# A change to a kernel

A Trainium2 kernel in Tile for eight cores. Each change is traced through the code before it is run; then its result is given, and at the end why.

## The inputs

From the reference program:

~~~python
D_MODEL = 2048
BATCH = 1
SEQ = 256
DEPTH = 1
MLA_HEADS = 16
MLA_QK_DIM = 128
MLA_V_DIM = 128
MLA_Q_RANK = 512
MLA_KV_RANK = 256
IDX_HEADS = 16
IDX_DIM = 64
IDX_TOPK_MAX = 256
Q_BLOCK = 128
GLA_HEADS = 4
GLA_KEY_DIM = D_MODEL // 2
GLA_VAL_DIM = D_MODEL
GLA_GATE_RANK = 16
GLA_GATE_TAU = 16.0
GLA_CHUNK = 64
FFN_HIDDEN = -(-8 * D_MODEL // (3 * 256)) * 256
N_MIXERS = 2
DEEPNORM_ALPHA = (2 * DEPTH) ** 0.25
DEEPNORM_BETA = (8 * DEPTH) ** -0.25
NORM_EPS = 1e-5
kernel_name = "hybrid_dsa_gla_deepnorm"
_drawn_inputs = setup_float32
def setup_float32(seed: int = 0) -> dict:
    key = jax.random.key(0)
    ks = iter(jax.random.split(key, 64))
    def nrm(shape, scale):
        return jax.random.normal(next(ks), shape, jnp.float32) * scale
    def gain(n):
        return 1.0 + nrm((n,), 0.02)
    D, F = D_MODEL, FFN_HIDDEN
    beta = DEEPNORM_BETA
    inp = {"x": nrm((BATCH, SEQ, D), 1.0)}
    inp["l0_w_in"] = nrm((D, MLA_Q_RANK + MLA_KV_RANK + IDX_DIM + IDX_HEADS), D ** -0.5)
    inp["l0_q_norm"] = gain(MLA_Q_RANK)
    inp["l0_kv_norm"] = gain(MLA_KV_RANK)
    inp["l0_w_uq"] = nrm((MLA_Q_RANK, MLA_HEADS * MLA_QK_DIM), MLA_Q_RANK ** -0.5)
    inp["l0_w_qidx"] = nrm((MLA_Q_RANK, IDX_HEADS * IDX_DIM), MLA_Q_RANK ** -0.5)
    inp["l0_w_uk"] = nrm((MLA_HEADS, MLA_QK_DIM, MLA_KV_RANK), MLA_KV_RANK ** -0.5)
    inp["l0_w_uv"] = nrm((MLA_HEADS, MLA_KV_RANK, MLA_V_DIM), MLA_KV_RANK ** -0.5)
    inp["l0_w_out"] = nrm((MLA_HEADS * MLA_V_DIM, D), beta * (MLA_HEADS * MLA_V_DIM) ** -0.5)
    inp["l0_ln1_g"] = gain(D)
    inp["l0_ln1_b"] = nrm((D,), 0.02)
    inp["l0_ffn_gate"] = nrm((D, F), D ** -0.5)
    inp["l0_ffn_up"] = nrm((D, F), D ** -0.5)
    inp["l0_ffn_down"] = nrm((F, D), beta * F ** -0.5)
    inp["l0_ln2_g"] = gain(D)
    inp["l0_ln2_b"] = nrm((D,), 0.02)
    inp["l1_w_in"] = nrm((D, 2 * GLA_KEY_DIM + 2 * GLA_VAL_DIM + GLA_GATE_RANK), D ** -0.5)
    inp["l1_w_gk_up"] = nrm((GLA_GATE_RANK, GLA_KEY_DIM), GLA_GATE_RANK ** -0.5)
    inp["l1_b_gk"] = nrm((GLA_KEY_DIM,), 0.1)
    inp["l1_head_norm"] = gain(GLA_VAL_DIM // GLA_HEADS)
    inp["l1_w_out"] = nrm((GLA_VAL_DIM, D), beta * GLA_VAL_DIM ** -0.5)
    inp["l1_ln1_g"] = gain(D)
    inp["l1_ln1_b"] = nrm((D,), 0.02)
    inp["l1_ffn_gate"] = nrm((D, F), D ** -0.5)
    inp["l1_ffn_up"] = nrm((D, F), D ** -0.5)
    inp["l1_ffn_down"] = nrm((F, D), beta * F ** -0.5)
    inp["l1_ln2_g"] = gain(D)
    inp["l1_ln2_b"] = nrm((D,), 0.02)
    return inp
def setup_float32(seed=0):
    import zlib
    import numpy as np
    out = dict(_drawn_inputs(seed))
    spreads = {}
    factors = {'l0_q_norm': 5.219,
     'l0_kv_norm': 8.0,
     'l0_ln1_g': 2.674,
     'l0_ln1_b': 2.734,
     'l0_ln2_g': 2.791,
     'l0_ln2_b': 2.75}
    for name, (base, spread) in spreads.items():
        noise = np.random.default_rng([zlib.crc32(name.encode()), seed]).standard_normal(out[name].shape)
        drawn = base * np.exp(spread * noise) if base else spread * noise
        out[name] = __import__('jax').numpy.asarray(drawn.astype(out[name].dtype))
    for name, factor in factors.items():
        out[name] = (out[name] * factor).astype(out[name].dtype)
    return out
def setup_inputs():
    return {k: jnp.asarray(v).astype(jnp.bfloat16) for k, v in setup_float32(0).items()}
~~~

## The kernel

This version passes the check below. Parts that the changes do not touch are left out, as marked.

~~~python
from contextlib import ExitStack
import concourse.bass as bass
import concourse.masks as masks
from concourse import mybir
BF = mybir.dt.bfloat16
F32 = mybir.dt.float32
I32 = mybir.dt.int32
ACT = mybir.ActivationFunctionType
ALU = mybir.AluOpType
AX = mybir.AxisListType
ENG = mybir.EngineType
ALL = ("core_a", "core_b", "hbm")
EPS = 1e-5
ALPHA = 2.0 ** 0.25
NEG = -1.0e30
P = 106
def input_shard_spec():
    return {
        "l0_w_in": (None, ALL),
        "l0_w_uq": (None, ALL),
        "l0_w_uk": (ALL, None, None),
        "l0_w_uv": (ALL, None, None),
        "l0_w_out": (None, ALL),
        "l0_ffn_gate": (None, ALL),
        "l0_ffn_up": (None, ALL),
        "l0_ffn_down": (ALL, None),
    }
def kernel(tc, ins, outs):
    nc = tc.nc
    V, S, T, GP = nc.vector, nc.scalar, nc.tensor, nc.gpsimd
# ... lines 31 to 33 left out
    with ExitStack() as es:
# ... lines 35 to 38 left out
        def sb(shape, dt, name):
            return pool.tile(shape, dt, name=name)
        def sa(shape, dt, name):
            return pool_a.tile(shape, dt, name=name)
        def bank(name, dt=F32):
            return pp.tile([128, 512 if dt == F32 else 1024], dt, name=name, tag="bank")
        def hold(name, dt=F32):
            return pp.tile([128, 512 if dt == F32 else 1024], dt, name=name, tag="hold", bufs=4)
        ld = nc.sync.dma_start
        OWN = sb([P, 8, 64], BF, "OWN")
        G = [sb([P, 8, 256], BF, f"G{l}") for l in range(2)]
        GS = sb([128, 8, 4], F32, "GS")
        MK = sb([128, 4, 128], BF, "MK")
        O = {g: sb([128, 8, 2, n], BF, f"O{g}") for g, n in (("A", 64), ("B", 128))}
        RG = {g: sb([128, 8, 2, n], BF, f"RG{g}") for g, n in (("A", 64), ("B", 128))}
        OE = [sb([128, 8, 64], BF, f"OE{i}") for i in range(2)]
        RGE = [sb([128, 8, 66], BF, f"RGE{i}") for i in range(2)]
        SR = [sb([128, 8, 2], F32, f"SR{a}") for a in range(2)]
        RES = {g: sb([128, 8, 16], BF, f"RES{g}") for g in "EACD"}
        Y = {g: sb([128, 8, n], BF, f"Y{g}") for g, n in (("H", 256), ("C", 128), ("D", 128))}
        OU = [sb([128, 16, 128], BF, f"OU{a}") for a in range(2)]
# ... lines 60 to 68 left out
        es.enter_context(tc.manual_schedule(engines={ENG.PE, ENG.Pool, ENG.DVE, ENG.Activation, ENG.SP}))
        def bcast(dst, src, **kw):
            sem = sems.pop(0)
            inc = cc.remote_dma_broadcast_einops(dst, src, remote_sem=sem, **kw)
            cc.wait_inc(sem, inc, acquire=[dst])
# ... lines 74 to 84 left out
        idb = sb([128, 128], BF, "idb")
# ... lines 86 to 101 left out
        lnrow = sa([16, 2, 128], BF, "lnrow")
# ... lines 103 to 124 left out
        def warm(n, w=512):
            wp = bank("warm")
            for _ in range(n):
                T.matmul(wp[:, 0:w], junk[:, 0:128], junk[:, 0:w], start=True, stop=True)
        ones_f = sb([128, 128], F32, "ones_f")
# ... lines 130 to 136 left out
        tm = sa([64, 65], F32, "tm")
# ... lines 138 to 147 left out
        def x_tr(a, h):
            for j0, j1, eng in ((0, 5, V.tensor_copy), (5, 8, S.copy)):
                tp = bank("tp", BF)
                for j in range(j0, j1):
                    T.transpose(tp[:, (j - j0) * 128 : (j - j0) * 128 + 128], xv[:, a, h, j], idb[:])
                eng(
                    xT[:, h, j0:j1, a * 128 : a * 128 + 128],
                    tp[:, 0 : (j1 - j0) * 128].rearrange("p (j t) -> p j t", t=128),
                )
        def x_mm(a, h):
            for j in range(8):
                T.matmul(pj[a][:P, 0:128], wi[:, h, j], xT[:, h, j, a * 128 : a * 128 + 128], start=h == 0 and j == 0, stop=h == 1 and j == 7)
        def pay_own(a):
            pv = pj[a][:P, 0:128].rearrange("p (s t) -> p s t", t=16)
            S.mul(pay_o[:, :, 0, a], pv, gcol[:])
            V.scalar_tensor_tensor(out=pay_o[:, :, 1, a], in0=pv, scalar=gcol[:], in1=pay_o[:, :, 0, a], op0=ALU.mult, op1=ALU.subtract)
        def pay_nat(a):
            for l, eng in ((0, S.copy), (1, V.tensor_copy)):
                eng(pay[:, l, a * 128 : a * 128 + 128].rearrange("p (s t) -> p s t", t=16), pay_o[:, :, l, a])
        swp = sa([64, 64], F32, "swp")
# ... lines 168 to 173 left out
        V.tensor_reduce(out=s0[:], in_=idf[:].rearrange("p (q c) -> p c q", q=4), axis=AX.X, op=ALU.add)
# ... lines 175 to 181 left out
        V.tensor_scalar(out=pi[:, 1:2], in0=pi[:, 0:1], scalar1=15, scalar2=None, op0=ALU.bitwise_and)
        V.tensor_scalar(out=pi[:, 2:3], in0=pi[:, 0:1], scalar1=16, scalar2=None, op0=ALU.bitwise_and)
        V.tensor_scalar(out=pi[:, 3:4], in0=pi[:, 0:1], scalar1=32, scalar2=None, op0=ALU.bitwise_and)
        pf = sa([64, 4], F32, "pf")
        V.tensor_copy(pf[:], pi[:])
        V.tensor_scalar(out=pf[:, 0:1], in0=pf[:, 2:3], scalar1=-8.0, scalar2=None, op0=ALU.mult)
        V.scalar_tensor_tensor(out=pf[:, 0:1], in0=pf[:, 3:4], scalar=4.0, in1=pf[:, 0:1], op0=ALU.mult, op1=ALU.add)
        V.tensor_tensor(out=pf[:, 0:1], in0=pf[:, 0:1], in1=pf[:, 1:2], op=ALU.subtract)
# ... lines 190 to 199 left out
        V.tensor_scalar(out=wdm[:], in0=wdm[:], scalar1=pf[:, 0:1], scalar2=0.0, op0=ALU.add, op1=ALU.is_gt)
        bia = sa([64, 128], F32, "bia")
        V.tensor_scalar(out=bia[:], in0=wdm[:, bass.ds(pid_v * (-16) + 112, 128)], scalar1=NEG, scalar2=None, op0=ALU.mult)
# ... lines 203 to 219 left out
        warm(4, 128)
        stp = bank("stp")
        for a in range(2):
            T.matmul(stp[:, 2 * a : 2 * a + 2], sq[:, a * 128 : a * 128 + 128], flg[:], start=True, stop=True)
        spay = sa([128, 4], F32, "spay")
        V.tensor_copy(spay[:], stp[:, 0:4])
        V.tensor_copy(swp[:, 0:32], idf[:64, 32:64])
        V.tensor_copy(swp[:, 32:64], idf[:64, 0:32])
        c16 = sa([16, 16, 8], BF, "c16")
        V.tensor_copy(c16[:], idf[0:16, 0:16].unsqueeze(2).broadcast_to([16, 16, 8]))
        eq8 = sa([128, 8], F32, "eq8")
        V.tensor_reduce(out=eq8[:], in_=idf[:].rearrange("p (c q) -> p q c", c=16), axis=AX.X, op=ALU.add)
        bones = sb([128, 16, 8], F32, "bones")
        V.tensor_scalar(out=bones[:], in0=eq8[:].unsqueeze(1).broadcast_to([128, 16, 8]), scalar1=1.0 / 2048, scalar2=None, op0=ALU.mult)
        ide = sb([128, 130], BF, "ide")
        V.tensor_copy(ide[:, 0:128], idf[:])
        V.memset(ide[:, 128:129], 1.0)
        V.memset(ide[:, 129:130], -1.0)
        idn = sb([128, 128], BF, "idn")
        V.tensor_scalar(out=idn[:], in0=idf[:], scalar1=-1.0, scalar2=None, op0=ALU.mult)
        bcast(GS[:], spay[:], repeat="R p f -> S p R f")
        xo = sa([128, 2, 256], BF, "xo")
        lnown = sa([2, 2, 128], BF, "lnown")
        wo = sb([128, 16, 256], BF, "wo")
        wor = ins["l0_w_out"].rearrange("(h p) c -> p h c", p=128)
# ... lines 245 to 248 left out
        dr = ins["l0_ffn_down"]
        def ld_g(c0, c1, k0, k1):
            d0 = c0 - 64 if c0 >= 64 else 640 + c0
            ld(out=gu[:, k0:k1, d0 : d0 + c1 - c0], in_=gr[:, k0:k1, c0:c1])
        def ld_u(c0, c1, k0, k1):
            ld(out=gu[:, k0:k1, 704 + c0 : 704 + c1], in_=ur[:, k0:k1, c0:c1])
        def hold_g(c, k):
            GP.memset(gu[0:1, k, c : c + 1], 0.0)
        GP.memset(xo[0:1, 0, 0:1], 0.0)
        ld(out=xo[:], in_=xr[:, :, bass.ds(pid_s * 256, 256)])
        for i, n_ in enumerate(("g", "b")):
            ld(out=lnown[:, i], in_=ins[f"l0_ln1_{n_}"][bass.ds(pid_s * 256, 256)].rearrange("(j p) -> j p", p=128))
        ld(out=wuq[:, 0:4], in_=ins["l0_w_uq"][0:424].rearrange("(r p) c -> p r c", p=P))
        ld(out=wuq[0:88, 4], in_=ins["l0_w_uq"][424:512])
        uv = ins["l0_w_uv"].rearrange("h r v -> r h v")
        ld(out=wo[:, 0:8], in_=wor[:, 0:8])
        ld(out=wuv[88:106, 0], in_=uv[0:18])
        ld(out=wuv[:, 1], in_=uv[18:124])
        ld(out=wuv[:, 2], in_=uv[124:230])
        ld(out=wuv[0:26, 3], in_=uv[230:256])
        ld(out=wo[:, 8:16], in_=wor[:, 8:16])
        for k in range(0, 16, 4):
            ld_g(64, 320, k, k + 4)
            if k < 12:
                ld_u(64, 320, k, k + 4)
        wl = sa([P, 2, 4, 32], BF, "wl")
        for l in range(2):
            GP.tensor_tensor(
                out=wl[:, l],
                in0=OWN[:, 7, l * 32 : l * 32 + 32].unsqueeze(1).broadcast_to([P, 4, 32]),
                in1=hsel[:].unsqueeze(2).broadcast_to([P, 4, 32]),
                op=ALU.mult,
            )
        wuk = sa([P, 4, 2, 128], BF, "wuk")
        for hh in range(2):
            tp = bank("tpk", BF)
            for r in range(4):
                T.transpose(tp[:P, r * 128 : r * 128 + 128], wukn[:, hh, r * P : r * P + P], idb[:])
            S.copy(wuk[:, :, hh], tp[:P, 0:512].rearrange("p (r d) -> p r d", r=4))
        kx = [sa([128, 256], BF, f"kx{l}") for l in range(2)]
        def kx_mm(l):
            kxp = bank(f"kxp{l}")
            T.matmul(kxp[:, 0:256], ksel[:].rearrange("p a d -> p (a d)"), G[l][:, 7], start=True, stop=True)
            S.copy(kx[l][:], kxp[:, 0:256])
        qi = [hold("qi0"), hold("qi1")]
        for b in range(2):
            for mm in range(4):
                m = 4 * b + mm
                for l in range(2):
                    for r in range(5):
                        T.matmul(qi[b][:, mm * 32 : mm * 32 + 32], wq[:, r, m * 128 : m * 128 + 128], OWN[:, r, l * 32 : l * 32 + 32], start=mm == 0 and l == 0 and r == 0, stop=l == 1 and r == 4, skip_group_check=True)
                if m == 5:
                    kx_mm(0)
            if b == 0:
                wcp = hold("wcp")
                for l in range(2):
                    T.matmul(wcp[:, 0:4], wl[:, l].rearrange("p a t -> p (a t)"), gsel[:], start=l == 0, stop=l == 1)
            qv = qi[b][:, 0:128].rearrange("p (m t) -> p m t", m=4)
            ms = slice(4 * b, 4 * b + 4)
            V.tensor_copy(bdh[0:64, ms, 0:32], qv[0:64])
            V.tensor_copy(bdh[64:128, ms, 32:64], qv[64:128])
            for e in range(2):
                ps, cs = slice(64 * e, 64 * e + 64), slice(32 * e, 32 * e + 32)
                V.tensor_tensor(out=bdl[ps, ms, cs], in0=qv[ps], in1=bdh[ps, ms, cs], op=ALU.subtract)
        wsel = sa([128, 4, 32], F32, "wsel")
        V.tensor_tensor(
            out=wsel[:],
            in0=s0[:].unsqueeze(1).broadcast_to([128, 4, 32]),
            in1=wcp[:, 0:4].unsqueeze(2).broadcast_to([128, 4, 32]),
            op=ALU.mult,
        )
        kps, qps = [], []
        def k_mm(hh, n0, n1):
            if n0 == 0:
                kps.append(hold("kp"))
            for n in range(n0, n1):
                T.matmul(kps[hh][:, 0:256], wuk[:, n // 2, hh], G[n % 2][:, 4 + n // 2], start=n == 0, stop=n == 7)
        ss = sa([128, 2, 2], F32, "ss")
        rsd = sa([128, 2, 2], F32, "rsd")
        scq = sa([128, 2], F32, "scq")
        dg = sa([128, 2, 128], F32, "dg")
        rls, lgs = [], {}
        def lg_a(g):
            lg = lgs[g] = (hold if g == 3 else bank)("lg")
            for w_ in (bdh, bdl):
                for mm in range(2):
                    T.matmul(lg[64 * mm : 64 * mm + 64, 0:256], w_[:, 2 * g + mm], kx[0][:], start=w_ is bdh, stop=False, skip_group_check=True)
        def lg_b(g):
            lg = lgs[g]
            for mm in range(2):
                T.matmul(lg[64 * mm : 64 * mm + 64, 0:256], bdh[:, 2 * g + mm], kx[1][:], start=False, stop=True, skip_group_check=True)
            rl = sa([128, 256], F32, f"rl{g}")
            rls.append(rl)
            if g % 2 == 0:
                S.activation(rl[:], lg[:, 0:256], ACT.Relu)
            else:
                V.tensor_scalar(out=rl[:], in0=lg[:, 0:256], scalar1=0.0, scalar2=None, op0=ALU.max)
        sc = hold("sc")
        def sc_mm(g):
            for h in range(2):
                T.matmul(sc[:, h * 32 : h * 32 + 32], rls[g][:, h * 128 : h * 128 + 128], wsel[:, g], start=g == 0 and h == 0, stop=g == 3, skip_group_check=True)
        gb = sb([128, 16, 2], BF, "gb")
        lno = sb([128, 2, 2], F32, "lno")
        lna = sb([128, 2, 2], F32, "lna")
        xg = sb([128, 2, 256], F32, "xg")
        xres = sb([128, 2, 256], F32, "xres")
        nab = sb([128, 2, 6, 2], F32, "nab")
        g2b2 = sb([128, 2, 128], BF, "g2b2")
        def vecs0():
            S.copy(lno[:].rearrange("p i m -> p (i m)"), tpl[:, 32:36])
            S.mul(lna[:].rearrange("p i m -> p (i m)"), tpl[:, 32:36], ALPHA)
            S.copy(gb[:], tpl[:, 0:32].rearrange("p (i k) -> p k i", i=2))
            for m in range(2):
                S.copy(RGE[m][:, :, 64:66], gb[:].rearrange("p (r m) c -> p r m c", m=2)[:, :, m])
        def vecs1():
            for m in range(2):
                S.mul(xg[:, m], tpx[:, m * 256 : m * 256 + 256], lna[:, 0, m : m + 1])
        def vecs2():
            S.mul(xres[:], tpx[:, 0:512].rearrange("p (m t) -> p m t", m=2), ALPHA)
        V.tensor_reduce(out=ss[:].rearrange("p a c -> p (a c)"), in_=GS[:].rearrange("p r c -> p c r"), axis=AX.X, op=ALU.add)
        lg_a(0)
        kx_mm(1)
        lg_a(1)
        lg_a(2)
# ... lines 373 to 376 left out
        lg_a(3)
        lg_b(3)
        sc_mm(0)
        sc_mm(1)
        sc_mm(2)
        for a in range(2):
            S.mul(dg[:, a], idf[:], rsd[:, a, 1:2])
        S.activation(dum[:], rsd[:, 0, 0:1], ACT.Exp)
        nscq = sa([128, 2], F32, "nscq")
        GP.tensor_scalar(out=scq[:], in0=rsd[:, :, 0], scalar1=128.0 ** -0.5, scalar2=None, op0=ALU.mult)
        GP.tensor_scalar(out=nscq[:], in0=rsd[:, :, 0], scalar1=-(128.0 ** -0.5), scalar2=None, op0=ALU.mult)
        sc_mm(3)
        k_mm(0, 0, 3)
        scs = sa([128, 64], F32, "scs")
        V.tensor_copy(scs[:], sc[:, 0:64])
        wt = bank("wt")
        T.transpose(wt[0:64, 0:128], scs[:], idf[:])
        W = sa([64, 128], F32, "W")
        V.tensor_tensor(out=W[:], in0=wt[0:64, 0:128], in1=bia[:], op=ALU.add)
        k_mm(0, 3, 8)
        tpl = bank("tpl", BF)
        for i in range(2):
            T.transpose(tpl[:, i * 16 : i * 16 + 16], lnrow[:, i], idb[0:16, 0:16])
            T.transpose(tpl[:, 32 + i * 2 : 34 + i * 2], lnown[:, i], idb[0:2, 0:2])
        tpx = bank("tpx", BF)
        for m in range(2):
            for a in range(2):
                T.transpose(tpx[:, m * 256 + a * 128 : m * 256 + a * 128 + 128], xo[:, a, m * 128 : m * 128 + 128], idb[:])
        vecs0()
        vecs1()
        kr = sa([128, 2, 256], F32, "kr")
        S.copy(kr[:, 0], kps[0][:, 0:256])
        Wk = sa([64, 128], F32, "Wk")
        mx = sa([64, 64], F32, "mx")
        def tk_max(i):
            V.max(mx[:, 8 * i : 8 * i + 8], (Wk if i else W)[:])
        def tk_rep(i):
            V.match_replace(out=Wk[:], in_to_replace=mx[:, 8 * i : 8 * i + 8], in_values=(Wk if i else W)[:], imm_value=-3.0e30)
        for i in range(8):
            tk_max(i)
            if i < 7:
                tk_rep(i)
        qh = sa([128, 2, 256], BF, "qh")
        ql = sa([128, 2, 256], BF, "ql")
        kh = sa([128, 2, 256], BF, "kh")
        kl = sa([128, 2, 256], BF, "kl")
        vv = sa([128, 2, 2, 128], BF, "vv")
        e_, r_ = slice(0, 64), slice(64, 256)
        GR = {"E": (0, 64, 0, 64), "A": (64, 64, 64, 128), "B": (128, 128, 0, 256)}
        mxa, nb, su, rs, pe, tpp, pT, op = {}, {}, {}, {}, {}, {}, {}, {}
        for g, (t0, nt, pb, n) in GR.items():
            ps = slice(pb, pb + nt)
            mxa[g] = sa([128, 2], F32, f"mxa{g}")[ps]
            nb[g] = sa([128, 2], F32, f"nb{g}")[ps]
            su[g] = sa([128, 2], F32, f"su{g}")[ps]
            rs[g] = sa([128, 2], F32, f"rs{g}")[ps]
            pe[g] = sa([128, 2, n], BF, f"pe{g}")[ps]
            pT[g] = sa([128, 2, max(n // 128, 1), nt], BF, f"pT{g}")
        mone = sa([64, 2], F32, "mone")
        GP.memset(mone[:], -1.0)
        def k_scale(cs):
            n = cs.stop - cs.start
            GP.tensor_tensor(out=kr[:, :, cs], in0=kr[:, :, cs], in1=rk[:, cs].unsqueeze(1).broadcast_to([128, 2, n]), op=ALU.mult)
        def q_mm(qp, cs, hh, o0, n0=0, n1=10):
            w = cs.stop - cs.start
            for n in range(n0, n1):
                r, l = n // 2, n % 2
                T.matmul(
                    qp[:, o0 : o0 + w],
                    wuq[:, r, hh * 128 : hh * 128 + 128],
                    G[l][:, r, cs],
                    start=o0 == 0 and n == 0,
                    stop=n == 9,
                    skip_group_check=True,
                )
        def q_hi(qp, cs, hs):
            w = cs.stop - cs.start
            S.copy(qh[:, hs, cs], qp[:, 0 : (hs.stop - hs.start) * w].rearrange("p (h t) -> p h t", t=w))
        def q_fix(qp, cs, hs):
            w = cs.stop - cs.start
            for hh in range(hs.start, hs.stop):
                o0 = (hh - hs.start) * w
                T.matmul(qp[:, o0 : o0 + w], idn[:], qh[:, hh, cs], start=False, stop=True, skip_group_check=True)
        def q_lo(qp, cs, hs):
            w = cs.stop - cs.start
            S.copy(ql[:, hs, cs], qp[:, 0 : (hs.stop - hs.start) * w].rearrange("p (h t) -> p h t", t=w))
        def k_lo(cs):
            GP.tensor_tensor(out=kl[:, :, cs], in0=kr[:, :, cs], in1=kh[:, :, cs], op=ALU.subtract)
        def v_mm(a):
            vp = bank("vp")
            for r in range(4):
                T.matmul(vp[:, 0:256], G[0][:, 4 + r, a * 128 : a * 128 + 128], wuv[:, r].rearrange("p h v -> p (h v)"), start=r == 0, stop=r == 3)
            return vp
        def v_ev(a, vp):
            S.mul(vv[:, a].rearrange("p h v -> p (h v)"), vp[:, 0:256], rsd[:, a, 1:2])
        sps = {}
        def sc_hh(g):
            t0, nt, pb, n = GR[g]
            sp = hold(f"sp{g}")
            sps[g] = sp[pb : pb + nt, 0 : 2 * n].rearrange("p (h s) -> p h s", h=2)
            for hh in range(2):
                T.matmul(sps[g][:, hh], qh[:, hh, t0 : t0 + nt], kh[:, hh, 0:n], start=hh == 0, stop=False, skip_group_check=True)
        def sc_rest(g, hs=(0, 1)):
            t0, nt, pb, n = GR[g]
            for hh in hs:
                T.matmul(sps[g][:, hh], ql[:, hh, t0 : t0 + nt], kh[:, hh, 0:n], start=False, stop=False, skip_group_check=True)
                T.matmul(sps[g][:, hh], qh[:, hh, t0 : t0 + nt], kl[:, hh, 0:n], start=False, stop=False, skip_group_check=True)
                if g == "E":
                    T.matmul(sps[g][:, hh], idb[:, 0:64], cm[:], start=False, stop=hh == 1, skip_group_check=True)
        def sc_qk(g):
            sc_hh(g)
            sc_rest(g)
        def sm_max(g):
            V.tensor_reduce(out=mxa[g], in_=sps[g], axis=AX.X, op=ALU.max)
        def sm_exp(g):
            for hh in range(2):
                sm_exp1(g, hh)
        def sm_exp1(g, hh):
            t0, nt, pb, n = GR[g]
            a = t0 // 128
            if True:
                S.activation(pe[g][:, hh], sps[g][:, hh], ACT.Exp, bias=nb[g][:, hh : hh + 1], scale=scq[pb : pb + nt, a : a + 1], accum_out=su[g][:, hh : hh + 1])
        rkp = bank("rkp")
        for a in range(2):
            T.matmul(rkp[:, a * 128 : a * 128 + 128], ones_f[:], dg[:, a], start=True, stop=True)
        rk = sa([128, 256], F32, "rk")
        S.copy(rk[:], rkp[:, 0:256])
        vecs2()
        k_mm(1, 0, 8)
        S.copy(kr[:, 1], kps[1][:, 0:256])
        def k_hi(cs):
            S.copy(kh[:, :, cs], kr[:, :, cs])
        all_, h0_, h1_ = slice(0, 256), slice(0, 1), slice(1, 2)
        k_scale(e_)
        k_hi(e_)
        k_lo(e_)
        k_scale(r_)
        q0 = hold("qp")
        q_mm(q0, all_, 0, 0)
        q_hi(q0, all_, h0_)
        qe = bank("qe")
        q_mm(qe, e_, 1, 0)
        q_hi(qe, e_, h1_)
        q1 = hold("qp")
        q_mm(q1, r_, 1, 0, 0, 5)
        q_fix(q0, all_, h0_)
        q_lo(q0, all_, h0_)
        q_fix(qe, e_, h1_)
        q_lo(qe, e_, h1_)
        q_mm(q1, r_, 1, 0, 5, 10)
        k_hi(r_)
        k_lo(r_)
        q_hi(q1, r_, h1_)
        sw = bank("sw")
        T.matmul(sw[0:64, 0:64], swp[:], mx[:], start=True, stop=True)
        sc_qk("E")
        V.tensor_tensor(out=tm[:, 0:63], in0=sw[0:64, 62::-1], in1=mx[:, 0:63], op=ALU.min)
        V.tensor_tensor(out=tm[:, 63:64], in0=sw[0:64, 63:64], in1=mx[:, 63:64], op=ALU.max)
        thr = sa([64, 1], F32, "thr")
        V.tensor_reduce(out=thr[:], in_=tm[:], axis=AX.X, op=ALU.max)
        sm_max("E")
        mneg = sa([64, 128], BF, "mneg")
        V.tensor_scalar(out=mneg[:], in0=W[:], scalar1=thr[:], scalar2=NEG, op0=ALU.is_lt, op1=ALU.mult)
        V.tensor_scalar(out=nb["E"], in0=mxa["E"], scalar1=scq[0:64, 0:1], scalar2=-1.0, op0=ALU.mult, op1=ALU.mult)
        vp0 = v_mm(0)
        q_fix(q1, r_, h1_)
        q_lo(q1, r_, h1_)
        vp = v_mm(1)
        sm_exp("E")
        v_ev(0, vp0)
        v_ev(1, vp)
        bcast(MK[:], mneg[:], repeat="R (j p) s -> S (R p) j s", sizes={"j": 4})
        hold_g(768, 12)
        ld_u(64, 320, 12, 16)
        def ld_c2(i, h=True):
            k = 4 * (i % 4)
            if h:
                hold_g(384 if i < 4 else 1152, k)
            if i < 4:
                ld_g(448, 704, k, k + 4)
            else:
                ld_u(448, 704, k, k + 4)
        def sm_mask(g):
            t0, nt, pb, n = GR[g]
            a = t0 // 128
            mkv = MK[:].rearrange("p (h a) s -> p a h s", a=2)[:, a, 0 : a + 1]
            for hh in range(2):
                T.matmul(sps[g][:, hh].rearrange("p (h s) -> p h s", h=a + 1), idb[:, pb : pb + nt], mkv, start=False, stop=hh == 1, skip_group_check=True)
        def sm_nb(g):
            t0, nt, pb, n = GR[g]
            a = t0 // 128
            V.tensor_scalar(out=nb[g], in0=mxa[g], scalar1=scq[pb : pb + nt, a : a + 1], scalar2=-1.0, op0=ALU.mult, op1=ALU.mult)
        def sm_div(g, hh):
            V.reciprocal(rs[g][:, hh : hh + 1], su[g][:, hh : hh + 1])
            V.tensor_scalar(out=pe[g][:, hh], in0=pe[g][:, hh], scalar1=rs[g][:, hh : hh + 1], scalar2=None, op0=ALU.mult)
        def sm_tr(g, hh):
            t0, nt, pb, n = GR[g]
            if g == "B" or hh == 0:
                tpp[g, hh] = (hold if g == "B" else bank)("tpp", BF)
            tp = tpp[g, hh if g == "B" else 0]
            w = min(n, 128)
            ns = max(n // 128, 1)
            o0 = 0 if g == "B" else hh * nt
            for s_ in range(ns):
                T.transpose(tp[0:w, o0 + s_ * nt : o0 + s_ * nt + nt], pe[g][:, hh, s_ * 128 : s_ * 128 + w], idb[pb : pb + nt, pb : pb + nt])
        def sm_pt(g, hh, eng):
            t0, nt, pb, n = GR[g]
            w = min(n, 128)
            if g == "B":
                eng(pT[g][0:w, hh].rearrange("p s t -> p (s t)"), tpp[g, hh][0:w, 0 : n // 128 * nt])
            else:
                eng(pT[g][0:w].rearrange("p h s t -> p (h s t)"), tpp[g, 0][0:w, 0 : 2 * nt])
        def sm_pv(g, hh):
            t0, nt, pb, n = GR[g]
            w = min(n, 128)
            ns = max(n // 128, 1)
            if hh == 0:
                op[g] = bank("op")
            for s_ in range(ns):
                T.matmul(op[g][:, hh * nt : hh * nt + nt], vv[0:w, s_, hh], pT[g][0:w, hh, s_], start=s_ == 0, stop=s_ == ns - 1)
        def sm_out(g, eng):
            nt = GR[g][1]
            oa = sa([128, 2, nt], BF, f"oo{g}")
            eng(oa[:], op[g][:, 0 : 2 * nt].rearrange("p (h t) -> p h t", h=2))
            if g == "E":
                for hh in range(2):
                    bcast(OE[hh][:], oa[:, hh], repeat="R p f -> S p R f")
            else:
                bcast(O[g][:], oa[:], repeat="R p h f -> S p R h f")
        rw = sb([128, 2, 256], BF, "rw")
        r2 = sb([128, 2, 256], BF, "r2")
        mps = {}
        def w_mm(g, ms=(0, 1)):
            nt = GR[g][1]
            mps.setdefault(g, [])
            for m in ms:
                mps[g].append(bank(f"mp{m}"))
            if g == "E":
                for hh in range(2):
                    for m in range(2):
                        for r in range(8):
                            T.matmul(mps[g][m][:, 0:nt], wo[:, 2 * r + hh, m * 128 : m * 128 + 128], OE[hh][:, r], start=hh + r == 0, stop=hh == 1 and r == 7)
                return
            for m in ms:
                for h in range(16):
                    T.matmul(mps[g][m][:, 0:nt], wo[:, h, m * 128 : m * 128 + 128], O[g][:, h // 2, h % 2], start=h == 0, stop=h == 15)
        rgs = {g: sb([128, 2, GR[g][1]], BF, f"rg{g}") for g in GR}
        def rg_ev1(g, m):
            t0, nt, pb, n = GR[g]
            V.scalar_tensor_tensor(out=rgs[g][:, m], in0=mps[g][m][:, 0:nt], scalar=lno[:, 0, m : m + 1], in1=xg[:, m, t0 : t0 + nt], op0=ALU.mult, op1=ALU.add)
        def rg_send_e(m):
            bcast(RGE[m][:, :, 0:64], rgs["E"][:, m], repeat="R p f -> S p R f")
        def rg_send(g):
            bcast(RG[g][:, :, :, 0 : GR[g][1]], rgs[g][:], repeat="R p m f -> S p R m f")
        def rg_ev(g):
            for m in range(2):
                rg_ev1(g, m)
            rg_send(g)
        def rw_ev(g):
            t0, nt, pb, n = GR[g]
            for m in range(2):
                V.tensor_tensor(out=rw[:, m, t0 : t0 + nt], in0=mps[g][m][:, 0:nt], in1=xres[:, m, t0 : t0 + nt], op=ALU.add)
            S.activation(r2[:, :, t0 : t0 + nt], rw[:, :, t0 : t0 + nt], ACT.Square)
        def stats(a):
            st = bank("st")
            for c, src in ((0, rw), (1, r2)):
                for m in range(2):
                    T.matmul(st[:, c : c + 1], src[:, m, a * 128 : a * 128 + 128], ones_b[:], start=m == 0, stop=m == 1)
            sl = sb([128, 2], F32, f"sl{a}")
            V.tensor_copy(sl[:], st[:, 0:2])
            bcast(SR[a][:], sl[:], repeat="R p f -> S p R f")
        V.reciprocal(rs["E"], su["E"])
        V.tensor_tensor(out=pe["E"], in0=pe["E"], in1=rs["E"].unsqueeze(2).broadcast_to([64, 2, 64]), op=ALU.mult)
        sc_qk("A")
        sc_hh("B")
        for hh in range(2):
            sm_tr("E", hh)
        sm_pt("E", 0, S.copy)
        sc_rest("B", (0,))
        for hh in range(2):
            sm_pv("E", hh)
        sc_rest("B", (1,))
        sm_out("E", S.copy)
        hold_g(256, 0)
        ld_g(320, 448, 0, 8)
        sm_mask("A")
        sm_mask("B")
        sm_max("A")
        sm_nb("A")
        sm_exp1("A", 0)
        sm_exp1("A", 1)
        sm_max("B")
        sm_nb("B")
        sm_exp("B")
        accs = {}
        HALF = {"C": slice(0, 64), "D": slice(64, 128), "B": slice(0, 128)}
        def gate_mm(g, i, parts=(0, 1)):
            if g != "A" and parts[0] == 0:
                accs[g, i] = hold("acc")
            acc = accs[g, i] if g != "A" else accs["E", i]
            w, o0 = {"E": (66, 0), "A": (64, 132), "B": (128, 0), "C": (64, 0), "D": (64, 0)}[g]
            if (g, i) == ("E", 0):
                for m in parts:
                    for part in range(2):
                        c0 = 768 * part
                        for r in range(8):
                            T.matmul(acc[:, part * w : part * w + w], gu[:, 2 * r + m, c0 : c0 + 128], RGE[m][:, r], start=part + m + r == 0, stop=m == 1 and r == 7, skip_group_check=True)
                return
            for part in parts if i < 5 else (0,):
                c0 = 768 * part + i * 128
                for k in range(16):
                    rhs = RG["B"][:, k // 2, k % 2, HALF[g]] if g in HALF else RGE[k % 2][:, k // 2] if g == "E" else RG[g][:, k // 2, k % 2]
                    T.matmul(acc[:, o0 + part * w : o0 + part * w + w], gu[:, k, c0 : c0 + 128], rhs, start=k == 0, stop=k == 15)
        w_mm("E")
        warm(2)
        sm_div("A", 0)
        V.reciprocal(rs["A"][:, 1:2], su["A"][:, 1:2])
        rg_ev1("E", 0)
        rg_send_e(0)
        V.tensor_scalar(out=pe["A"][:, 1], in0=pe["A"][:, 1], scalar1=rs["A"][:, 1:2], scalar2=None, op0=ALU.mult)
        rg_ev1("E", 1)
        rg_send_e(1)
        for hh in range(2):
            sm_tr("A", hh)
        V.reciprocal(rs["B"], su["B"])
        sm_pt("A", 0, V.tensor_copy)
        for hh in range(2):
            V.tensor_scalar(out=pe["B"][:, hh], in0=pe["B"][:, hh], scalar1=rs["B"][:, hh : hh + 1], scalar2=None, op0=ALU.mult)
        gp2 = bank("gp2")
        T.matmul(gp2[:, 0:256], c16[:].rearrange("p a b -> p (a b)"), ln2r[:].rearrange("p i n -> p (i n)"), start=True, stop=True)
        for hh in range(2):
            sm_pv("A", hh)
        sm_out("A", S.copy)
        hold_g(256, 8)
        ld_g(320, 448, 8, 16)
        gate_mm("E", 0, (0,))
        for hh in range(2):
            sm_tr("B", hh)
        sm_pt("B", 0, V.tensor_copy)
        sm_pt("B", 1, S.copy)
        gate_mm("E", 0, (1,))
        for hh in range(2):
            sm_pv("B", hh)
        sm_out("B", S.copy)
        rw_ev("E")
        S.copy(g2b2[:], gp2[:, 0:256].rearrange("p (i n) -> p i n", i=2))
        es_a.close()
        pool_b = es.enter_context(tc.sbuf_pool(name="sbb", bufs=1, reuse_waits="tile"))
        def sc_(shape, dt, name, bufs=1):
            return pool_b.tile(shape, dt, name=name, tag=name, bufs=bufs)
# ... lines 727 to 730 left out
        def ln1(a):
            su = sc_([128, 2], F32, f"lsu{a}")
            V.tensor_reduce(out=su[:], in_=SR[a][:].rearrange("p r c -> p c r"), axis=AX.X, op=ALU.add)
            V.tensor_scalar(out=su[:], in0=su[:], scalar1=1.0 / 2048, scalar2=None, op0=ALU.mult)
            nv = sc_([128, 2], F32, f"lnv{a}")
            V.scalar_tensor_tensor(out=nv[:, 0:1], in0=su[:, 0:1], scalar=su[:, 0:1], in1=su[:, 1:2], op0=ALU.mult, op1=ALU.subtract)
            if a == 0:
                S.activation(nv[:, 0:1], nv[:, 0:1], ACT.Abs_reciprocal_sqrt, bias=epsv[:], scale=-1.0)
            else:
                V.tensor_scalar(out=nv[:, 0:1], in0=nv[:, 0:1], scalar1=-1.0, scalar2=EPS, op0=ALU.mult, op1=ALU.add)
                GP.tensor_tensor(out=nv[:, 0:1], in0=nv[:, 0:1], in1=mhalf[:], op=ALU.pow)
            V.tensor_scalar(out=nv[:, 1:2], in0=su[:, 0:1], scalar1=nv[:, 0:1], scalar2=-1.0, op0=ALU.mult, op1=ALU.mult)
            nh = sc_([128, 2], BF, f"lnh{a}")
            V.tensor_copy(nh[:], nv[:])
# ... lines 745 to 747 left out
            for c in range(2):
                V.tensor_scalar(out=d2[:, 0, c], in0=idb[:], scalar1=nv[:, c : c + 1], scalar2=None, op0=ALU.mult)
                V.tensor_scalar(out=d2[:, 1, c], in0=idb[:], scalar1=nl[:, c : c + 1], scalar2=None, op0=ALU.mult)
            return d2
        def ln1_bc(a, d2):
            bp = bank("bp")
            for l in range(2):
                T.matmul(bp[:, 0:256], ones_w[:], d2[:, l].rearrange("p c t -> p (c t)"), start=l == 0, stop=l == 1)
            bc = sc_([128, 2, 128], F32, f"bc{a}")
            S.copy(bc[:], bp[:, 0:256].rearrange("p (c t) -> p c t", c=2))
            lnb.append(bc)
        evq = []
        def gate_ev(g, i, flush=False):
            evq.append(gate_ev1(g, i))
            while len(evq) > (0 if flush else 1):
                evq.pop(0)()
# ... lines 764 to 806 left out
        def resid_send(a, xb):
            for i in range(2):
                bcast(RES["EACD"[2 * a + i]][:], xb[:, i].rearrange("p s m t -> p s (m t)"), rearrange="R p S f -> S p R f")
        ysH = sc_([128, 8, 2, 16, 8], BF, "ysH")
        ysC = sc_([128, 8, 16, 8], BF, "ysC")
        ysD = sc_([128, 8, 16, 8], BF, "ysD")
        def down(yp, ts, b0, b1, k0, k1, first, last, bb=None):
            nt = ts.stop - ts.start
            bb = b0 if bb is None else bb
# ... lines 816 to 825 left out
        def y_ev(eng, ys, yp, b0, b1):
            eng(
                ys[:, :, b0:b1].rearrange("p s b t -> p b s t"),
                yp[:, 0 : (b1 - b0) * 64].rearrange("p (b s t) -> p b s t", s=8, t=8),
            )
        def y_ev_h(eng, yp, b0, b1):
            for g in range(2):
                eng(
                    ysH[:, :, g, b0:b1].rearrange("p s b t -> p b s t"),
                    yp[:, 0 : (b1 - b0) * 128].rearrange("p (b g s t) -> p g b s t", g=2, s=8, t=8)[:, g],
                )
        def ysend(g, ys, b0, b1):
            bcast(Y[g][:, :, 8 * b0 : 8 * b1], ys[:, :, b0:b1].rearrange("p s b t -> p s (b t)"), rearrange="R p S f -> S p R f")
        YG = {"E": ("H", 0, 0, 0), "A": ("H", 128, 0, 1), "C": ("C", 0, 1, 0), "D": ("D", 0, 1, 1)}
# ... lines 840 to 846 left out
        def z_res(g):
            z = zps[g] = bank("z")
            T.matmul(z[:, 0:130], RES[g][:].rearrange("p r f -> p (r f)"), ide[:], start=True, stop=False)
        def z_mm(g):
            y, c0 = YG[g][0:2]
            for r in range(8):
                T.matmul(zps[g][:, 0:130], Y[y][:, r, c0 : c0 + 128], ide[:], start=False, stop=r == 7)
        ysum = {g: sc_([128, 128], BF, f"ysum{g}") for g in "EA"}
        def z_sum_e():
            e1 = sc_([128, 4, 128], F32, "e1")
            GP.tensor_tensor(out=e1[:], in0=Y["H"][:, 0:4, 0:128], in1=Y["H"][:, 4:8, 0:128], op=ALU.add)
            GP.tensor_tensor(out=e1[:, 0:2], in0=e1[:, 0:2], in1=e1[:, 2:4], op=ALU.add)
            GP.tensor_tensor(out=ysum["E"][:], in0=e1[:, 0], in1=e1[:, 1], op=ALU.add)
        def z_sum_a():
            a1 = sc_([128, 128], F32, "a1")
            V.tensor_reduce(out=a1[:], in_=Y["H"][:, :, 128:256].rearrange("p r f -> p f r"), axis=AX.X, op=ALU.add)
            V.tensor_copy(ysum["A"][:], a1[:])
        def z_h(g):
            z_res(g)
            T.matmul(zps[g][:, 0:130], ysum[g][:], ide[:], start=False, stop=True)
        def z_st(g):
            st = zst[g]
            if g in "CD":
                V.tensor_copy(st[:, 128:130], zps[g][:, 128:130])
            else:
                V.tensor_copy(st[:, 0:130], zps[g][:, 0:130])
            zq = sc_([128, 128], F32, f"zq{g}")
            S.activation(zq[:], zps[g][:, 0:128], ACT.Square, accum_out=st[:, 130:131])
        bo = bones[:].rearrange("p a b -> p (a b)")
        def ln2_tz(g, src, nm):
            t = tz[g] = sc_([128, 128], F32, f"tz{g}")
            V.scalar_tensor_tensor(out=t[:], in0=src, scalar=nm, in1=g2b2[:, 0], op0=ALU.add, op1=ALU.mult)
        def ln2_ea():
            mz = bank("mz")
            T.matmul(mz[:, 0:4], bo, stEA[:, :, 128:130], start=True, stop=False, skip_group_check=True)
            T.matmul(mz[:, 4:6], bo, stEA[:, :, 130], start=False, stop=True, skip_group_check=True)
            for i in range(2):
                V.scalar_tensor_tensor(out=var[:, i : i + 1], in0=mz[:, 2 * i : 2 * i + 1], scalar=mz[:, 2 * i + 1 : 2 * i + 2], in1=epsv[:], op0=ALU.mult, op1=ALU.add)
            V.tensor_tensor(out=var[:, 0:2], in0=mz[:, 4:6], in1=var[:, 0:2], op=ALU.add)
            GP.tensor_tensor(out=rst[:, 0:2], in0=var[:, 0:2], in1=mhalf[:].broadcast_to([128, 2]), op=ALU.pow)
            for i, g in enumerate("EA"):
                ln2_tz(g, zst[g][:, 0:128], mz[:, 2 * i + 1 : 2 * i + 2])
        def ln2_a(g):
            mz, mq = hold("mz"), hold("mq")
            T.matmul(mz[:, 0:2], bo, zst[g][:, 128:130], start=True, stop=True)
            T.matmul(mq[:, 0:1], bo, zst[g][:, 130:131], start=True, stop=True)
            i = "EACD".index(g)
            V.scalar_tensor_tensor(out=var[:, i : i + 1], in0=mz[:, 0:1], scalar=mz[:, 1:2], in1=epsv[:], op0=ALU.mult, op1=ALU.add)
            S.activation(rst[:, i : i + 1], mq[:, 0:1], ACT.Abs_reciprocal_sqrt, bias=var[:, i : i + 1])
            ln2_tz(g, zps[g][:, 0:128], mz[:, 1:2])
        def ln2_b(g, i):
            zo = sc_([128, 128], BF, f"zo{g}")
            V.scalar_tensor_tensor(out=zo[:], in0=tz[g][:], scalar=rst[:, i : i + 1], in1=g2b2[:, 1], op0=ALU.mult, op1=ALU.add)
            return zo
        def o_send(g, zo, c0, c1):
            a, p0 = YG[g][2], 64 * YG[g][3]
            bcast(OU[a][p0 : p0 + 64, c0:c1], zo[8 * c0 : 8 * c1], repeat="R (c p) n -> S (R p) c n", sizes={"c": c1 - c0})
        def o_store(a, p0, p1, c0, c1, q_):
            q_.dma_start(
                out=out[0, a * 128 + p0 : a * 128 + p1, 128 * c0 : 128 * c1],
                in_=OU[a][p0:p1, c0:c1].rearrange("p c n -> p (c n)"),
            )
# ... lines 909 to 1032 left out
~~~

## The check

Each version is built for the chip and then run in the instruction-level simulator with its race detector on. The run must end, and the outputs must be finite and agree with the reference within bounds. A version can fail by a data race, a semaphore race, a deadlock, NaN or inf, wrong values, a read of memory that it has not written, or a refusal by the build. The simulator fills memory that was never written with NaN and refuses most reads of bytes that still belong to an earlier tile. Tile gives a tile its slot at its first write; tiles of one tag take their slots in the order in which the code first writes them, while other ready work may be reordered; a deadlock over slots is found when the kernel is built.

## Change 1, to the kernel above

~~~diff
--- before.py
+++ after.py
@@ -267,9 +267,9 @@
         ld(out=wuv[:, 2], in_=uv[124:230])
         ld(out=wuv[0:26, 3], in_=uv[230:256])
         ld(out=wo[:, 8:16], in_=wor[:, 8:16])
-        for k in range(0, 16, 4):
+        for k in range(0, 12, 4):
             ld_g(64, 320, k, k + 4)
-            if k < 12:
+            if k < 8:
                 ld_u(64, 320, k, k + 4)
         wl = sa([P, 2, 4, 32], BF, "wl")
         for l in range(2):
@@ -317,12 +317,10 @@
             in1=wcp[:, 0:4].unsqueeze(2).broadcast_to([128, 4, 32]),
             op=ALU.mult,
         )
-        kps, qps = [], []
-        def k_mm(hh, n0, n1):
-            if n0 == 0:
-                kps.append(hold("kp"))
+        def k_mm(kp, cs, hh, o0, n0=0, n1=8):
+            w = cs.stop - cs.start
             for n in range(n0, n1):
-                T.matmul(kps[hh][:, 0:256], wuk[:, n // 2, hh], G[n % 2][:, 4 + n // 2], start=n == 0, stop=n == 7)
+                T.matmul(kp[:, o0 : o0 + w], wuk[:, n // 2, hh], G[n % 2][:, 4 + n // 2, cs], start=o0 == 0 and n == 0, stop=n == 7, skip_group_check=True)
         ss = sa([128, 2, 2], F32, "ss")
         rsd = sa([128, 2, 2], F32, "rsd")
         scq = sa([128, 2], F32, "scq")
@@ -357,6 +355,7 @@
         def vecs0():
             S.copy(lno[:].rearrange("p i m -> p (i m)"), tpl[:, 32:36])
             S.mul(lna[:].rearrange("p i m -> p (i m)"), tpl[:, 32:36], ALPHA)
+        def vecs0b():
             S.copy(gb[:], tpl[:, 0:32].rearrange("p (i k) -> p k i", i=2))
             for m in range(2):
                 S.copy(RGE[m][:, :, 64:66], gb[:].rearrange("p (r m) c -> p r m c", m=2)[:, :, m])
@@ -386,42 +385,31 @@
         GP.tensor_scalar(out=scq[:], in0=rsd[:, :, 0], scalar1=128.0 ** -0.5, scalar2=None, op0=ALU.mult)
         GP.tensor_scalar(out=nscq[:], in0=rsd[:, :, 0], scalar1=-(128.0 ** -0.5), scalar2=None, op0=ALU.mult)
         sc_mm(3)
-        k_mm(0, 0, 3)
+        rkp = bank("rkp")
+        T.matmul(rkp[:, 0:128], ones_f[:], dg[:, 0], start=True, stop=True)
+        e_, r_ = slice(0, 64), slice(64, 256)
+        ke = bank("ke")
+        for hh in range(2):
+            k_mm(ke, e_, hh, 64 * hh)
         scs = sa([128, 64], F32, "scs")
         V.tensor_copy(scs[:], sc[:, 0:64])
         wt = bank("wt")
         T.transpose(wt[0:64, 0:128], scs[:], idf[:])
         W = sa([64, 128], F32, "W")
         V.tensor_tensor(out=W[:], in0=wt[0:64, 0:128], in1=bia[:], op=ALU.add)
-        k_mm(0, 3, 8)
-        tpl = bank("tpl", BF)
-        for i in range(2):
-            T.transpose(tpl[:, i * 16 : i * 16 + 16], lnrow[:, i], idb[0:16, 0:16])
-            T.transpose(tpl[:, 32 + i * 2 : 34 + i * 2], lnown[:, i], idb[0:2, 0:2])
-        tpx = bank("tpx", BF)
-        for m in range(2):
-            for a in range(2):
-                T.transpose(tpx[:, m * 256 + a * 128 : m * 256 + a * 128 + 128], xo[:, a, m * 128 : m * 128 + 128], idb[:])
-        vecs0()
-        vecs1()
-        kr = sa([128, 2, 256], F32, "kr")
-        S.copy(kr[:, 0], kps[0][:, 0:256])
         Wk = sa([64, 128], F32, "Wk")
         mx = sa([64, 64], F32, "mx")
         def tk_max(i):
             V.max(mx[:, 8 * i : 8 * i + 8], (Wk if i else W)[:])
         def tk_rep(i):
             V.match_replace(out=Wk[:], in_to_replace=mx[:, 8 * i : 8 * i + 8], in_values=(Wk if i else W)[:], imm_value=-3.0e30)
-        for i in range(8):
-            tk_max(i)
-            if i < 7:
-                tk_rep(i)
+        kr = sa([128, 2, 256], F32, "kr")
+        rk = sa([128, 256], F32, "rk")
         qh = sa([128, 2, 256], BF, "qh")
         ql = sa([128, 2, 256], BF, "ql")
         kh = sa([128, 2, 256], BF, "kh")
         kl = sa([128, 2, 256], BF, "kl")
         vv = sa([128, 2, 2, 128], BF, "vv")
-        e_, r_ = slice(0, 64), slice(64, 256)
         GR = {"E": (0, 64, 0, 64), "A": (64, 64, 64, 128), "B": (128, 128, 0, 256)}
         mxa, nb, su, rs, pe, tpp, pT, op = {}, {}, {}, {}, {}, {}, {}, {}
         for g, (t0, nt, pb, n) in GR.items():
@@ -496,66 +484,6 @@
             a = t0 // 128
             if True:
                 S.activation(pe[g][:, hh], sps[g][:, hh], ACT.Exp, bias=nb[g][:, hh : hh + 1], scale=scq[pb : pb + nt, a : a + 1], accum_out=su[g][:, hh : hh + 1])
-        rkp = bank("rkp")
-        for a in range(2):
-            T.matmul(rkp[:, a * 128 : a * 128 + 128], ones_f[:], dg[:, a], start=True, stop=True)
-        rk = sa([128, 256], F32, "rk")
-        S.copy(rk[:], rkp[:, 0:256])
-        vecs2()
-        k_mm(1, 0, 8)
-        S.copy(kr[:, 1], kps[1][:, 0:256])
-        def k_hi(cs):
-            S.copy(kh[:, :, cs], kr[:, :, cs])
-        all_, h0_, h1_ = slice(0, 256), slice(0, 1), slice(1, 2)
-        k_scale(e_)
-        k_hi(e_)
-        k_lo(e_)
-        k_scale(r_)
-        q0 = hold("qp")
-        q_mm(q0, all_, 0, 0)
-        q_hi(q0, all_, h0_)
-        qe = bank("qe")
-        q_mm(qe, e_, 1, 0)
-        q_hi(qe, e_, h1_)
-        q1 = hold("qp")
-        q_mm(q1, r_, 1, 0, 0, 5)
-        q_fix(q0, all_, h0_)
-        q_lo(q0, all_, h0_)
-        q_fix(qe, e_, h1_)
-        q_lo(qe, e_, h1_)
-        q_mm(q1, r_, 1, 0, 5, 10)
-        k_hi(r_)
-        k_lo(r_)
-        q_hi(q1, r_, h1_)
-        sw = bank("sw")
-        T.matmul(sw[0:64, 0:64], swp[:], mx[:], start=True, stop=True)
-        sc_qk("E")
-        V.tensor_tensor(out=tm[:, 0:63], in0=sw[0:64, 62::-1], in1=mx[:, 0:63], op=ALU.min)
-        V.tensor_tensor(out=tm[:, 63:64], in0=sw[0:64, 63:64], in1=mx[:, 63:64], op=ALU.max)
-        thr = sa([64, 1], F32, "thr")
-        V.tensor_reduce(out=thr[:], in_=tm[:], axis=AX.X, op=ALU.max)
-        sm_max("E")
-        mneg = sa([64, 128], BF, "mneg")
-        V.tensor_scalar(out=mneg[:], in0=W[:], scalar1=thr[:], scalar2=NEG, op0=ALU.is_lt, op1=ALU.mult)
-        V.tensor_scalar(out=nb["E"], in0=mxa["E"], scalar1=scq[0:64, 0:1], scalar2=-1.0, op0=ALU.mult, op1=ALU.mult)
-        vp0 = v_mm(0)
-        q_fix(q1, r_, h1_)
-        q_lo(q1, r_, h1_)
-        vp = v_mm(1)
-        sm_exp("E")
-        v_ev(0, vp0)
-        v_ev(1, vp)
-        bcast(MK[:], mneg[:], repeat="R (j p) s -> S (R p) j s", sizes={"j": 4})
-        hold_g(768, 12)
-        ld_u(64, 320, 12, 16)
-        def ld_c2(i, h=True):
-            k = 4 * (i % 4)
-            if h:
-                hold_g(384 if i < 4 else 1152, k)
-            if i < 4:
-                ld_g(448, 704, k, k + 4)
-            else:
-                ld_u(448, 704, k, k + 4)
         def sm_mask(g):
             t0, nt, pb, n = GR[g]
             a = t0 // 128
@@ -645,18 +573,112 @@
             sl = sb([128, 2], F32, f"sl{a}")
             V.tensor_copy(sl[:], st[:, 0:2])
             bcast(SR[a][:], sl[:], repeat="R p f -> S p R f")
-        V.reciprocal(rs["E"], su["E"])
-        V.tensor_tensor(out=pe["E"], in0=pe["E"], in1=rs["E"].unsqueeze(2).broadcast_to([64, 2, 64]), op=ALU.mult)
-        sc_qk("A")
-        sc_hh("B")
+        def k_hi(cs):
+            S.copy(kh[:, :, cs], kr[:, :, cs])
+        def k_ev(kp, cs):
+            w = cs.stop - cs.start
+            S.copy(kr[:, :, cs], kp[:, 0 : 2 * w].rearrange("p (h t) -> p h t", t=w))
+        all_, both = slice(0, 256), slice(0, 2)
+        for i in range(3):
+            tk_max(i)
+            tk_rep(i)
+        S.copy(rk[:, e_], rkp[:, e_])
+        k_ev(ke, e_)
+        k_scale(e_)
+        k_hi(e_)
+        k_lo(e_)
+        qe = bank("qe")
+        for hh in range(2):
+            q_mm(qe, e_, hh, 64 * hh)
+        q_hi(qe, e_, both)
+        tpl = bank("tpl", BF)
+        for i in range(2):
+            T.transpose(tpl[:, i * 16 : i * 16 + 16], lnrow[:, i], idb[0:16, 0:16])
+            T.transpose(tpl[:, 32 + i * 2 : 34 + i * 2], lnown[:, i], idb[0:2, 0:2])
+        tpx = bank("tpx", BF)
+        for m in range(2):
+            for a in range(2):
+                T.transpose(tpx[:, m * 256 + a * 128 : m * 256 + a * 128 + 128], xo[:, a, m * 128 : m * 128 + 128], idb[:])
+        kR = hold("kR")
+        k_mm(kR, r_, 0, 0, 0, 3)
+        q_fix(qe, e_, both)
+        q_lo(qe, e_, both)
+        k_mm(kR, r_, 0, 0, 3, 6)
+        sc_qk("E")
+        k_mm(kR, r_, 0, 0, 6, 8)
+        k_mm(kR, r_, 1, 192)
+        rkr = bank("rkr")
+        T.matmul(rkr[:, 0:64], ones_f[:], dg[:, 0, 64:128], start=True, stop=True)
+        T.matmul(rkr[:, 64:192], ones_f[:], dg[:, 1], start=True, stop=True)
+        vp0 = v_mm(0)
+        vecs0()
+        vecs1()
+        sm_max("E")
+        GP.tensor_scalar(out=nb["E"], in0=mxa["E"], scalar1=nscq[0:64, 0:1], scalar2=None, op0=ALU.mult)
+        sm_exp("E")
+        v_ev(0, vp0)
+        for i in range(3, 6):
+            tk_max(i)
+            if i == 5:
+                V.reciprocal(rs["E"], su["E"])
+            tk_rep(i)
+        S.copy(rk[:, r_], rkr[:, 0:192])
+        k_ev(kR, r_)
+        k_scale(r_)
+        GP.tensor_tensor(out=pe["E"], in0=pe["E"], in1=rs["E"].unsqueeze(2).broadcast_to([64, 2, 64]), op=ALU.mult)
+        qR = hold("qR")
+        q_mm(qR, r_, 0, 0)
         for hh in range(2):
             sm_tr("E", hh)
         sm_pt("E", 0, S.copy)
-        sc_rest("B", (0,))
+        q_mm(qR, r_, 1, 192, 0, 4)
         for hh in range(2):
             sm_pv("E", hh)
-        sc_rest("B", (1,))
         sm_out("E", S.copy)
+        hold_g(768, 8)
+        ld_u(64, 320, 8, 12)
+        ld_g(64, 320, 12, 16)
+        for i in range(6, 8):
+            tk_max(i)
+            if i < 7:
+                tk_rep(i)
+        q_mm(qR, r_, 1, 192, 4, 10)
+        k_hi(r_)
+        k_lo(r_)
+        q_hi(qR, r_, both)
+        vp = v_mm(1)
+        q_fix(qR, r_, both)
+        q_lo(qR, r_, both)
+        v_ev(1, vp)
+        vecs0b()
+        vecs2()
+        sw = bank("sw")
+        T.matmul(sw[0:64, 0:64], swp[:], mx[:], start=True, stop=True)
+        V.tensor_tensor(out=tm[:, 0:63], in0=sw[0:64, 62::-1], in1=mx[:, 0:63], op=ALU.min)
+        V.tensor_tensor(out=tm[:, 63:64], in0=sw[0:64, 63:64], in1=mx[:, 63:64], op=ALU.max)
+        thr = sa([64, 1], F32, "thr")
+        V.tensor_reduce(out=thr[:], in_=tm[:], axis=AX.X, op=ALU.max)
+        mneg = sa([64, 128], BF, "mneg")
+        V.tensor_scalar(out=mneg[:], in0=W[:], scalar1=thr[:], scalar2=NEG, op0=ALU.is_lt, op1=ALU.mult)
+        bcast(MK[:], mneg[:], repeat="R (j p) s -> S (R p) j s", sizes={"j": 4})
+        hold_g(768, 12)
+        ld_u(64, 320, 12, 16)
+        def ld_c2(i, h=True):
+            k = 4 * (i % 4)
+            if h:
+                hold_g(384 if i < 4 else 1152, k)
+            if i < 4:
+                ld_g(448, 704, k, k + 4)
+            else:
+                ld_u(448, 704, k, k + 4)
+        sc_qk("A")
+        sc_hh("B")
+        sc_rest("B")
+        w_mm("E")
+        rg_ev1("E", 0)
+        rg_send_e(0)
+        rg_ev1("E", 1)
+        rg_send_e(1)
         hold_g(256, 0)
         ld_g(320, 448, 0, 8)
         sm_mask("A")
@@ -687,15 +709,10 @@
                 for k in range(16):
                     rhs = RG["B"][:, k // 2, k % 2, HALF[g]] if g in HALF else RGE[k % 2][:, k // 2] if g == "E" else RG[g][:, k // 2, k % 2]
                     T.matmul(acc[:, o0 + part * w : o0 + part * w + w], gu[:, k, c0 : c0 + 128], rhs, start=k == 0, stop=k == 15)
-        w_mm("E")
         warm(2)
         sm_div("A", 0)
         V.reciprocal(rs["A"][:, 1:2], su["A"][:, 1:2])
-        rg_ev1("E", 0)
-        rg_send_e(0)
         V.tensor_scalar(out=pe["A"][:, 1], in0=pe["A"][:, 1], scalar1=rs["A"][:, 1:2], scalar2=None, op0=ALU.mult)
-        rg_ev1("E", 1)
-        rg_send_e(1)
         for hh in range(2):
             sm_tr("A", hh)
         V.reciprocal(rs["B"], su["B"])
~~~

### Trace

1. Hunks in order.
 - Weight prefetch: loop shortened to `range(0, 12, 4)`, `ld_u` for `k < 8`. Touches `gu` and the SP queue.
 - `k_mm` now takes a tile, slice and offset; `kps` and `qps` go.
 - `vecs0` split, with `gb` and `RGE[m][:, :, 64:66]` moving to `vecs0b`.
 - Early section: `rkp` covers only `dg[:, 0]`; `ke` ("bank") replaces part of the old k work; the `tpl`, `tpx` and eight-round top-k blocks leave; `rk`, `e_`, `r_` move up.
 - The straight-line q/k/softmax "E" block is removed.
 - A new block after `stats`: top-k split 3/3/2, tiles `qe`, `kR`, `rkr`, `qR`, "E" attention ahead of `MK`, loads with `hold_g(768, 8)`, and `w_mm("E")`, `rg_ev1`, `rg_send_e` ahead of `sm_mask`.
 - The old calls of `w_mm("E")` and the RGE sends are removed.

2. Is all of `gu` still loaded? Early: g at k=0, 4, 8; u at k=0, 4. Later: `ld_u(64, 320, 8, 12)`, `ld_g(64, 320, 12, 16)`, then `ld_u(64, 320, 12, 16)`. That is g for 0..15 and u for 0..15. `hold_g(768, 8)` writes column 768, k 8; `ld_u(64, ...)` starts at 704+64=768, so the DMA overwrites the zero and Tile orders it behind the memset. The first `gate_mm("E", 0)` reads columns 0..127 and 768..895, all issued earlier. Nothing is missing.

3. Do two heads in one bank keep their sums? `k_mm(ke, e_, hh, 64 * hh)`: hh=0, n=0 has `start=o0 == 0 and n == 0` true; n=1..7 add on columns 0..63. hh=1 starts at column 64 with start false. The Trainium skill's PSUM page says first_mm clears the bits of the whole bank in the written quadrants, and a later write without it overwrites where the bit is clear; so n=0 of hh=1 overwrites and n=1..7 add. For `kR`, w=192: hh=0 in pieces 0..2, 3..5, 6..7 on columns 0..191, hh=1 on 192..383, inside 512. `sc_qk("E")` between pieces starts in its own bank, so it cannot clear these bits. `qR` follows the same plan: hh=1 as n 0..3, then 4..9.

4. Do the readers use the same layout? `k_ev` reads `kp[:, 0 : 2 * w]` as h by t with t=w: 128 columns for `ke`, 384 for `kR`. `q_fix` with `both` uses `o0 = (hh - hs.start) * w`, giving 0 and 64, or 0 and 192; `q_hi` and `q_lo` read `(hs.stop - hs.start) * w` columns as h by t with t=w, which gives the same offsets. They match the matmul offsets. `q_fix` adds minus `qh` with start false on columns whose bits are set.

5. Is `rk` right? `rkp[:, 0:128]` is ones times diag of tokens 0..127; `rk[:, e_]` takes 0..63. `rkr[:, 0:64]` uses `dg[:, 0, 64:128]`, tokens 64..127; `rkr[:, 64:192]` uses `dg[:, 1]`, tokens 128..255. The second start clears bits but not data, and the first result needs no more adds. `S.copy(rk[:, r_], rkr[:, 0:192])` then fills 64..255. Each `k_scale(cs)` follows its `rk` and `kr` copy.

6. New operands on Pool: `GP.tensor_scalar(out=nb["E"], in0=mxa["E"], scalar1=nscq[0:64, 0:1], ...)` has all SBUF operands, partitions 0..63, fp32. `nscq` is written as -(128^-0.5) times `rsd`, so the product equals the old `scq * -1`. The `pe["E"]` multiply is SBUF too. No PSUM operand reaches Pool.

7. "hold" slots, four, in first-write order: qi0, qi1, wcp, lg3, sc, kR, spE, qR, spA, spB, acc, tppB, tppB. `sc` is done at the `scs` copy, `kR` at `k_ev(kR, r_)`, spE at `sm_exp("E")`, `qR` at `q_lo(qR, ...)`. Each is traced before the tile that needs a fourth successor: at spB only spA and finished `qR` stand beside it. At acc, spA is live; the two tpp come after both `sm_exp1("A", ...)` and `sm_exp("B")`. No shortage.

8. "bank" slots: four at most, since "hold" takes four of eight. Does the long life of `tpl` (until `vecs0b`) and `tpx` (until `vecs2`) starve the tag? Order: rkp, ke, wt, qe, tpl, tpx, rkr, vp0, tppE, opE, vp, sw, mp0, mp1. At tpl, rkp has its read by `S.copy(rk[:, e_], ...)`; at tpx, ke has `k_ev`. At rkr, wt has the `W` read. At vp0, `q_lo(qe, ...)` has freed qe. Now tpl, tpx, rkr, vp0 are live: all four.

9. tppE needs a fifth. Under strict rotation it would wait for tpl, whose last reader `vecs0b` lies on Scalar behind `sm_pt("E", 0, S.copy)`, which waits for tppE: a cycle. Is rotation strict? The passing code has mp0, mp1, warm, tppA and then gp2 while mp0 is held until `rw_ev("E")`, whose DVE add sits behind `sm_pt("B", 0, V.tensor_copy)`, which needs PE work behind gp2. With four slots strict rotation would lock there, so a slot is taken from whatever is free. Here `v_ev(0, vp0)` and `S.copy(rk[:, r_], rkr[:, 0:192])` precede tppE in the code and do not depend on it, so two slots come free. opE takes the second; vp gets tppE's after `sm_pt`; sw follows `vecs0b`, `vecs2` and `v_ev(1, vp)`. mp0 and mp1 then find room.

10. mp0 and mp1 now live from before `sm_mask` to `rw_ev("E")`. Between lie warm, tppA, gp2, opA, opB, as previously: mp0, mp1, gp2 plus one turning slot. `sm_out("A")` frees opA before opB. It still fits.

11. Engine-order cycles. Chain: PE `sc_qk("E")` needs `kl` from Pool and `ql` from Scalar, both fed by earlier `ke` and `qe`. DVE does three top-k rounds, `sm_max("E")`, then rounds 3..5 with `V.reciprocal(rs["E"], su["E"])` at i=5. Scalar's order is `vecs0`, `vecs1`, `sm_exp("E")`, `v_ev(0)`, `rk`, `k_ev(kR)`; its inputs are earlier on PE or Pool. Pool's `k_scale(r_)` waits for `k_ev(kR)`, then scales `pe["E"]`; PE runs qR's first head, then `sm_tr("E")`. No arrow returns to later work.

12. Broadcasts. The OE pair now pops semaphores before MK, the same on all eight cores; each call pops its own and waits with `acquire=[dst]`. `w_mm("E")` waits for OE, whose sending needs nothing from behind `w_mm`. DVE's `rg_ev1("E")` now stands before `sm_max("A")`; it waits only on `w_mm`. Every core sends OE before stalling there, so cores cannot lock each other. `gb` into `RGE[..., 64:66]` precedes `gate_mm("E", 0)` and is disjoint from columns 0:64.

13. First writes before reads: `lno`, `lna` in `vecs0` before `vecs1` and `rg_ev1`; `xres` in `vecs2` before `rw_ev`; `vv[:, 0]` by `v_ev(0)` before `sm_pv("E")`, `vv[:, 1]` before B; all 64 columns of `mx` by round 7 before `sw`. `qh`, `kh` of `r_` precede `sc_qk("A")`. Helpers `sm_tr`, `w_mm`, `rg_send_e` are defined above the new block. A left-out line still naming `kps` or `all_` cannot be excluded, though `all_` is still defined.

14. Weighing: no printed line breaks a value, an order or a shape. The riskiest new access is tppE with `tpl` and `tpx` held; it is closed by `v_ev(0, vp0)` and the `rk[:, r_]` copy freeing two banks ahead of it. The forecast is a pass, the remaining doubt being a slot deadlock.

Verdict before the run: it passes the check (chance of passing: 80 in 100).

### Result

The version passed the check.

## Why change 1 passed

A near version read memory that it had not written, or went out of bounds:

~~~text
concourse.bass_interp.WorkerFailure: Worker process crashed during simulation: 3 (exit code 1), 6 (exit code 1), 8 (exit code 1)
Worker 3 raised RuntimeError: Attempt to read data for sbuf tensor lna_529 (id: 90) accessed memory that's uninitialized
(The other workers' errors are in this exception's `raised`, and on stderr.)
~~~

From that version to this one:

~~~diff
--- before.py
+++ after.py
@@ -356,4 +356,5 @@
             S.copy(lno[:].rearrange("p i m -> p (i m)"), tpl[:, 32:36])
             S.mul(lna[:].rearrange("p i m -> p (i m)"), tpl[:, 32:36], ALPHA)
+        def vecs0b():
             S.copy(gb[:], tpl[:, 0:32].rearrange("p (i k) -> p k i", i=2))
             for m in range(2):
@@ -611,4 +612,5 @@
         T.matmul(rkr[:, 64:192], ones_f[:], dg[:, 1], start=True, stop=True)
         vp0 = v_mm(0)
+        vecs0()
         vecs1()
         sm_max("E")
@@ -649,5 +651,5 @@
         q_lo(qR, r_, both)
         v_ev(1, vp)
-        vecs0()
+        vecs0b()
         vecs2()
         sw = bank("sw")
~~~

The place that could break was the split of `vecs0`. `vecs1` computes `S.mul(xg[:, m], ..., lna[:, 0, m : m + 1])`, and `lna` is written only by `S.mul(lna[...], tpl[:, 32:36], ALPHA)` inside `vecs0`. `vecs1` now runs beside `sm_max("E")`, while the `gb`/`RGE` copies are put off until after `v_ev(1, vp)`.

The near version left `vecs0` whole and called it at that later place, so `vecs1` read `lna` before any write. Its message names that tensor: "sbuf tensor lna_529 ... uninitialized". The lines that differ are the `def vecs0b():` cut, the added `vecs0()` before `vecs1()`, and `vecs0b()` in the old late call.

The rule comes from the message and the check's text: most reads of unwritten memory, this one of `lna` among them, are refused. Tile orders a reader only behind writes traced before it, so a later write cannot serve it. In this version `vecs0()` writes `lno` and `lna` first. `vecs0b` can wait, since `RGE[m][:, :, 64:66]` is first read in `gate_mm("E", 0, ...)`, traced after it.

The two-head banks also hold: one start per bank, disjoint columns, as the PSUM page of the Trainium skill allows.

On a chip. No chip run of this version is shown, and a pass in the simulator leaves that open.

The trace in hindsight. Step 13 decided it: "`lno`, `lna` in `vecs0` before `vecs1` and `rg_ev1`". Step 14 ranked another access, the slot of tppE, as riskiest; no deadlock arose there.

Step 7 is false in "qi0, qi1, wcp": the `wcp` matmuls stand at the end of the pass `b == 0`, before the first write of `qi[1]`, so the order is qi0, wcp, qi1. It also calls spA live at acc, although the last reads of spA, in `sm_exp1("A", ...)`, are traced before acc and `sm_tr("A", hh)` ahead of it on PE needs them. Neither slip changes its count. Step 8's "at tpx, ke has `k_ev`" is right: `tpx` is the sixth bank, and `k_ev(ke, e_)` is traced before it. Step 12's "disjoint from columns 0:64" is right.

Step 9 infers free-slot choice from the passing code, a guess about the allocator; the pass shows that no slot deadlock arose here. Steps 2 and 13 could not see the left-out lines; the pass settles that none still needed `kps`.

To carry over. When a helper is split so that part of it runs later, list each tile it wrote and check that the first traced reader of each still comes after the piece that now writes it.
